# A change to a kernel

A Trainium2 kernel in Tile for eight cores. Each change is traced through the code before it is run; then its result is given, and at the end why.

## The inputs

From the reference program:

~~~python
D_MODEL = 1024
BATCH = 1
SEQ = 4096
DEPTH = 1
CHUNK = 64
D_MIX = D_MODEL
D_SSM = D_MIX // 2
SSM_GROUP = 16
SSM_GROUPS = D_SSM // SSM_GROUP
SSM_STATE = 64
D_ATTN = D_MIX - D_SSM
HEAD_DIM = 64
N_Q_HEADS = D_ATTN // HEAD_DIM
N_KV_HEADS = 2
Q_PER_KV = N_Q_HEADS // N_KV_HEADS
WINDOW = 128
WINDOW_CHUNKS = WINDOW // CHUNK
NUM_BUCKETS = 32
MAX_DISTANCE = 128
RMS_EPS = 1e-6
NEG_INF = -1e30
KV_WIDTH = N_KV_HEADS * HEAD_DIM
SPLITS = (D_SSM, 2 * D_SSM, 2 * D_SSM + D_ATTN, 2 * D_SSM + D_ATTN + KV_WIDTH, 2 * D_SSM + D_ATTN + 2 * KV_WIDTH)
D_IN = 2 * D_SSM + D_ATTN + 2 * KV_WIDTH + D_ATTN
kernel_name = "hymba_s5_swa_sink_hybrid"
_drawn_inputs = setup_float32
def setup_float32(seed: int = 0) -> dict:
    key = jax.random.key(0)
    ks = jax.random.split(key, 18)
    f32 = jnp.float32
    nrm = lambda k, shp, sc: jax.random.normal(k, shp, f32) * sc
    x = jax.random.normal(ks[0], (BATCH, SEQ, D_MODEL), f32)
    norm_g = 1.0 + nrm(ks[1], (DEPTH, D_MODEL), 0.02)
    w_in = nrm(ks[2], (DEPTH, D_MODEL, D_IN), D_MODEL ** -0.5)
    ssm_lambda_re = -0.5 + nrm(ks[3], (DEPTH, SSM_GROUPS, SSM_STATE), 0.01)
    ssm_lambda_im = (jnp.pi * jnp.arange(SSM_STATE, dtype=f32))[None, None, :] + nrm(ks[4], (DEPTH, SSM_GROUPS, SSM_STATE), 0.01)
    ssm_log_dt = jax.random.uniform(ks[5], (DEPTH, SSM_GROUPS), f32, math.log(1e-3), math.log(1e-1))
    ssm_b_re = nrm(ks[6], (DEPTH, SSM_GROUPS, SSM_STATE, SSM_GROUP), (2 * SSM_GROUP) ** -0.5)
    ssm_b_im = nrm(ks[7], (DEPTH, SSM_GROUPS, SSM_STATE, SSM_GROUP), (2 * SSM_GROUP) ** -0.5)
    ssm_c_re = nrm(ks[8], (DEPTH, SSM_GROUPS, SSM_GROUP, SSM_STATE), SSM_STATE ** -0.5)
    ssm_c_im = nrm(ks[9], (DEPTH, SSM_GROUPS, SSM_GROUP, SSM_STATE), SSM_STATE ** -0.5)
    ssm_d = nrm(ks[10], (DEPTH, D_SSM), 1.0)
    ssm_glu_w = nrm(ks[11], (DEPTH, D_SSM, D_SSM), D_SSM ** -0.5)
    ssm_glu_b = nrm(ks[12], (DEPTH, D_SSM), 0.01)
    attn_sinks = nrm(ks[13], (DEPTH, N_Q_HEADS), 0.5)
    rel_bias = nrm(ks[14], (NUM_BUCKETS, N_Q_HEADS), 0.1)
    w_out = nrm(ks[15], (DEPTH, D_MIX, D_MODEL), D_MIX ** -0.5)
    final_norm_g = 1.0 + nrm(ks[16], (D_MODEL,), 0.02)
    return {"x": x, "norm_g": norm_g, "w_in": w_in,
            "ssm_lambda_re": ssm_lambda_re, "ssm_lambda_im": ssm_lambda_im, "ssm_log_dt": ssm_log_dt,
            "ssm_b_re": ssm_b_re, "ssm_b_im": ssm_b_im, "ssm_c_re": ssm_c_re, "ssm_c_im": ssm_c_im,
            "ssm_d": ssm_d, "ssm_glu_w": ssm_glu_w, "ssm_glu_b": ssm_glu_b,
            "attn_sinks": attn_sinks, "rel_bias": rel_bias, "w_out": w_out, "final_norm_g": final_norm_g}
def setup_float32(seed=0):
    import zlib
    import numpy as np
    out = dict(_drawn_inputs(seed))
    spreads = {}
    factors = {'norm_g': 8.0,
     'ssm_lambda_re': 64.0,
     'ssm_lambda_im': 32.072,
     'ssm_log_dt': 33.352,
     'ssm_b_re': 45.496,
     'ssm_b_im': 45.56,
     'ssm_c_re': 45.312,
     'ssm_c_im': 45.736,
     'ssm_glu_b': 64.0,
     'attn_sinks': 8.0,
     'rel_bias': 8.0,
     'final_norm_g': 8.198}
    for name, (base, spread) in spreads.items():
        noise = np.random.default_rng([zlib.crc32(name.encode()), seed]).standard_normal(out[name].shape)
        drawn = base * np.exp(spread * noise) if base else spread * noise
        out[name] = __import__('jax').numpy.asarray(drawn.astype(out[name].dtype))
    for name, factor in factors.items():
        out[name] = (out[name] * factor).astype(out[name].dtype)
    return out
def setup_inputs():
    return {k: jnp.asarray(v).astype(jnp.bfloat16) for k, v in setup_float32(0).items()}
~~~

## The kernel

This version passes the check below. Parts that the changes do not touch are left out, as marked.

~~~python
import numpy as np
import ml_dtypes
import concourse.bass as bass
import concourse.tile as tile
from concourse import mybir
from concourse.libnrt import (
    PhysicalAddress,
    get_dma_mask_from_physical,
    logical_to_physical_core_id,
)
F32 = mybir.dt.float32
BF = mybir.dt.bfloat16
HF = mybir.dt.float16
ALU = mybir.AluOpType
ACT = mybir.ActivationFunctionType
AX = mybir.AxisListType
NPBF = ml_dtypes.bfloat16
NCORE = 8
N_ARMS = 256
ROWS = 512
DM = 1024
KT = 8
G = 4
NCH = 512
TWO_PI = 2.0 * np.pi
MAGIC = 12582912.0
C1 = 6.28125
C2 = float(np.float32(TWO_PI - 6.28125))
EPS = 1e-6
ALL = ("core_a", "core_b", "hbm")
def input_shard_spec():
    return {
        "ssm_lambda_re": (None, ALL, None),
        "ssm_lambda_im": (None, ALL, None),
        "ssm_log_dt": (None, ALL),
# ... lines 36 to 41 left out
def _bucket_onehot():
    idx = np.arange(192)
    n = 127 - idx
    half, exact = 16, 8
    a = np.abs(n)
    with np.errstate(all="ignore"):
        large = exact + (
            np.log(np.maximum(a, 1).astype(np.float32) / np.float32(exact))
            / np.float32(np.log(128 / exact))
            * np.float32(half - exact)
        ).astype(np.int32)
    large = np.minimum(large, half - 1)
    b = np.where(n < 0, half, 0) + np.where(a < exact, a, large)
    oh = np.zeros((32, 192), np.float32)
    oh[np.minimum(b, 31), idx] = 1.0
    return oh
def _rank_targets(arm):
    me = arm.logical % NCORE
    base = arm.logical - me
    out = []
    for r in range(NCORE):
        ph = logical_to_physical_core_id(base + r, arm.node_id_4)
# ... lines 64 to 66 left out
    return me, out
def _spread(targets):
    order = sorted(range(NCORE), key=lambda r: bin(targets[r][1]).count("1"))
    taken = 0
    masks = [0] * NCORE
# ... lines 72 to 78 left out
def kernel(tc, ins, outs):
    nc = tc.nc
    out = outs[0]
    x_in = ins["x"]
    V, S, P, T = nc.vector, nc.scalar, nc.gpsimd, nc.tensor
    ident_c = nc.inline_tensor(np.eye(128).astype(NPBF), name="c_ident")
    anti = np.zeros((128, 128), np.float32)
    for hf in range(2):
        for i in range(64):
            anti[hf * 64 + i, hf * 64 + 63 - i] = 1.0
    anti_c = nc.inline_tensor(anti.astype(NPBF), name="c_anti")
    onehot_c = nc.inline_tensor(_bucket_onehot().astype(NPBF), name="c_onehot")
    mask = np.zeros((8, 64), np.float32)
# ... lines 92 to 132 stand in the diff
                nc.sync.dma_start(
                    out=xr[:, i, :],
                    in_=x_in[0, bass.ds(pid_s * 512 + i * 128, 128), :],
                )
            w_v = ins["w_in"][0].rearrange("(k p) n -> p k n", p=128)
# ... lines 138 to 169 stand in the diff
            b1r = ct([128, G, 16], BF, "b1r")
            b2r = ct([128, G, 16], BF, "b2r")
            cs1 = ct([64, 128], BF, "cs1")
# ... lines 173 to 214 stand in the diff
            nc.sync.dma_start(
                out=fg_row[:],
                in_=ins["final_norm_g"][:].unsqueeze(0).to_broadcast([128, DM]),
            )
            def rstd_of(src_sq, n):
# ... lines 220 to 226 stand in the diff
                junk = wk.tile([128, DM], BF, tag="junk", name="junk")
                ssq = wk.tile([128, 1], F32, tag="ssq", name="ssq", bufs=4)
                S.activation(junk[0:n, :], src, ACT.Square, accum_out=ssq[0:n, :])
                rs = rstd_of(ssq, n)
                xn = wk.tile([128, DM], HF, tag="xn", name="xn")
                V.scalar_tensor_tensor(xn[0:n, :], src, rs[:], ng_row[0:n, :], ALU.mult, ALU.mult)
                tp = psum([128, KT, 128], HF)
                for k in range(KT):
                    T.transpose(tp[:, k, 0:n], xn[0:n, k * 128 : (k + 1) * 128], ident16[0:n, 0:n])
                if ev == 0:
# ... lines 237 to 244 stand in the diff
                pu = psum()
                for k in range(KT):
                    T.matmul(pu[:], lhsT=xTu[:, k, i, :], rhs=W["u"][:, k, :], start=k == 0, stop=k == KT - 1)
                (S.copy if i % 2 else V.tensor_copy)(Vt[:, :, i, :], pu[:].rearrange("p (g h) -> p g h", h=16))
            U_s = ct([128, 32, 64], BF, "U_s", "us_yt")
            idv = ident[:].rearrange("p (c e) -> p e c", e=2)
            for q4 in range(4):
                pt = psum([128, 8, 64])
                for gg in range(8):
                    g = q4 * 8 + gg
                    for e in range(2):
                        T.matmul(
# ... lines 257 to 262 left out
                (S.copy if q4 % 2 else V.tensor_copy)(U_s[:, q4 * 8 : q4 * 8 + 8, :], pt[:])
            for arm in tc.SwitchCoreId([mybir.EngineType.Pool], n=N_ARMS):
                me, tg = _rank_targets(arm)
                ms_ = _spread(tg)
                cc.remote_dma_fused(
                    [
                        bass.RemoteDMATransfer(
                            dma_engine_mask=ms_[r],
                            srcs=[U_s[:, 4 * r : 4 * r + 4, :].rearrange("p g c -> p (g c)")],
                            dsts=[bass.Dst(U_all[:, me, :], rid=tg[r][0].rid, pnc=tg[r][0].pnc, write_sem=cc.sems[0].sem)],
                            alu_op=bass.HOSTGEN_ALU_COPY,
                        )
# ... lines 275 to 288 stand in the diff
            for hf in range(2):
                nc.sync.dma_start(
                    out=w_out[hf * 64 : hf * 64 + 64, 4:8, :],
                    in_=wo[512 + hf * 256 : 768 + hf * 256, :].rearrange("(a p) n -> p a n", p=64),
                )
            def small(name, shape=(128, G), dt=F32):
                return ct(shape, dt, name)
            dtv = small("dtv")
            S.activation(dtv[:], ldt[:], ACT.Exp)
            av = small("av")
            V.tensor_tensor(av[:], lre[:], dtv[:], ALU.mult)
            th = small("th")
            V.tensor_tensor(th[:], lim[:], dtv[:], ALU.mult)
            kk = small("kk")
            V.tensor_scalar(kk[:], th[:], 1.0 / TWO_PI, None, ALU.mult)
            V.tensor_scalar(kk[:], kk[:], MAGIC, -MAGIC, ALU.add, ALU.add)
            thr = small("thr")
            V.scalar_tensor_tensor(thr[:], kk[:], -C1, th[:], ALU.mult, ALU.add)
            V.scalar_tensor_tensor(thr[:], kk[:], -C2, thr[:], ALU.mult, ALU.add)
            tau = small("tau")
            V.tensor_scalar(tau[:], thr[:], 1.0 / TWO_PI, None, ALU.mult)
            def sincos(ang, shape, name, sin_out, cos_out, eng):
                rk = wk.tile(list(shape), F32, tag="rk_" + name, name="rk", bufs=1)
                V.tensor_scalar(rk[:], ang, MAGIC, -MAGIC, ALU.add, ALU.add)
                eng.tensor_tensor(ang, ang, rk[:], ALU.subtract)
# ... lines 314 to 320 stand in the diff
            magn = small("magn", (128, G, 16))
            V.tensor_tensor(magn[:], nv, av[:].unsqueeze(2).to_broadcast([128, G, 16]), ALU.mult)
            S.activation(magn[:], magn[:], ACT.Exp)
            r8 = small("r8")
            S.activation(r8[:], av[:], ACT.Exp, scale=8.0)
            f8 = small("f8")
            V.tensor_scalar(f8[:], tau[:], 8.0, None, ALU.mult)
            V.tensor_scalar(kk[:], f8[:], MAGIC, -MAGIC, ALU.add, ALU.add)
            V.tensor_tensor(f8[:], f8[:], kk[:], ALU.subtract)
            P1 = small("P1", (128, G, 16))
            P2 = small("P2", (128, G, 16))
            sincos(angn[:], (128, G, 16), "n", P2[:], P1[:], V)
            sn = ct([128, G, NCH], BF, "sn")
# ... lines 334 to 340 stand in the diff
            lref = small("lref")
            limf = small("limf")
            V.tensor_copy(lref[:], lre[:])
            V.tensor_copy(limf[:], lim[:])
            den = small("den")
            t0 = small("t0")
            V.tensor_tensor(den[:], lref[:], lref[:], ALU.mult)
            V.tensor_tensor(t0[:], limf[:], limf[:], ALU.mult)
            V.tensor_tensor(den[:], den[:], t0[:], ALU.add)
            V.reciprocal(den[:], den[:])
            nre = small("nre")
            aim = small("aim")
            V.tensor_scalar(nre[:], P1[:, :, 6], -1.0, None, ALU.add)
# ... lines 354 to 356 left out
            V.tensor_tensor(cfr[:], nre[:], lref[:], ALU.mult)
            V.tensor_tensor(t0[:], aim[:], limf[:], ALU.mult)
            V.tensor_tensor(cfr[:], cfr[:], t0[:], ALU.add)
            V.tensor_tensor(cfr[:], cfr[:], den[:], ALU.mult)
            V.tensor_tensor(cfi[:], aim[:], lref[:], ALU.mult)
            V.tensor_tensor(t0[:], nre[:], limf[:], ALU.mult)
            V.tensor_tensor(cfi[:], cfi[:], t0[:], ALU.subtract)
# ... lines 364 to 370 stand in the diff
            B2 = small("B2", sh16)
            tb = small("tb", sh16)
            V.tensor_tensor(B1[:], b1r[:], cfr_b, ALU.mult)
            V.tensor_tensor(tb[:], b2s[:], cfi_b, ALU.mult)
            V.tensor_tensor(B1[:], B1[:], tb[:], ALU.add)
            V.tensor_tensor(B2[:], b2s[:], cfr_b, ALU.mult)
            V.tensor_tensor(tb[:], b1r[:], cfi_b, ALU.mult)
            V.tensor_tensor(B2[:], B2[:], tb[:], ALU.subtract)
            pc = psum([128, 128], BF)
            T.transpose(pc[:, 0:64], cs1[:], ident[0:64, 0:64])
# ... lines 381 to 387 stand in the diff
                return p[:, :, off : off + 8].unsqueeze(3).to_broadcast(sh4)
            def bh(b):
                return b[:].unsqueeze(2).to_broadcast(sh4)
            Xe = ct([128, G, 15, 16], BF, "Xe")
            P.memset(Xe[:, :, 8:15, :], 0.0)
            tA = wk.tile(sh4, F32, tag="tA", name="tA")
            tB = wk.tile(sh4, F32, tag="tB", name="tB")
            P.tensor_tensor(tA[:], bt(P1, 0), bh(B1), ALU.mult)
            V.tensor_tensor(tB[:], bt(P2, 0), bh(B2), ALU.mult)
            V.tensor_tensor(Xe[:, :, 0:8, :], tA[:], tB[:], ALU.add)
            Wc = ct(sh4, BF, "Wc")
            Ws = ct(sh4, BF, "Ws")
            tA = wk.tile(sh4, F32, tag="tA", name="tA")
            tB = wk.tile(sh4, F32, tag="tB", name="tB")
            P.tensor_tensor(tA[:], bt(P1, 8), bh(c1), ALU.mult)
            P.tensor_tensor(tB[:], bt(P2, 8), bh(c2), ALU.mult)
            P.tensor_tensor(Wc[:], tA[:], tB[:], ALU.add)
            tA = wk.tile(sh4, F32, tag="tA", name="tA")
            tB = wk.tile(sh4, F32, tag="tB", name="tB")
            P.tensor_tensor(tA[:], bt(P1, 8), bh(c2), ALU.mult)
            P.tensor_tensor(tB[:], bt(P2, 8), bh(c1), ALU.mult)
            P.tensor_tensor(Ws[:], tA[:], tB[:], ALU.subtract)
            Win = ct([128, G, 128], BF, "Win")
            Win2 = ct([128, G, 128], BF, "Win2")
            pw = psum([128, G, 128], BF)
            for g in range(G):
                T.transpose(pw[:, g, :], Xe[:, g, 0:8, :].rearrange("p t h -> p (t h)"), ident[:])
# ... lines 415 to 417 left out
            ptp = psum([128, G, 8, 16])
            for g in range(G):
                for to in range(8):
                    T.matmul(
                        ptp[:, g, to, :],
                        lhsT=Xe[:, g, 7 - to : 15 - to, :].rearrange("p t h -> p (t h)"),
                        rhs=c1[:, g, :],
# ... lines 425 to 427 left out
            dg = wk.tile(sh4, F32, tag="tA", name="dg")
            P.tensor_tensor(
                dg[:],
                ident[:].rearrange("p (t h) -> p t h", h=16).unsqueeze(1).to_broadcast(sh4),
                d_bc[:].unsqueeze(2).to_broadcast(sh4),
                ALU.mult,
# ... lines 434 to 444 stand in the diff
            P.memset(Zs[:, :, 0:1], 0.0)
            Uv = U_all[:].rearrange("p r (g c) -> p r g c", g=G)
            for g in range(G):
                e1 = psum()
                e2 = psum()
                T.matmul(e1[:], lhsT=Win[:, g, :], rhs=Uv[:, :, g, :], start=True, stop=True)
                T.matmul(e2[:], lhsT=Win2[:, g, :], rhs=Uv[:, :, g, :], start=True, stop=True)
                m1 = wk.tile([128, NCH], F32, tag="m1", name="m1")
                m2 = wk.tile([128, NCH], F32, tag="m2", name="m2")
                V.tensor_tensor(m1[:], e1[:], cs[:, g, :], ALU.mult)
                V.tensor_tensor(m2[:], e2[:], sn[:, g, :], ALU.mult)
                P.tensor_tensor(m1[:], m1[:], m2[:], ALU.add)
                z = wk.tile([128, NCH], BF, tag="z", name="z")
                V.tensor_tensor_scan(z[:], r8[:, g : g + 1].to_broadcast([128, NCH]), m1[:], 0.0, ALU.mult, ALU.add)
                V.tensor_tensor(Zc[:, g, 1:], z[:], cs[:, g, :], ALU.mult)
                P.tensor_tensor(Zs[:, g, 1:], z[:], sn[:, g, :], ALU.mult)
            Ug = ct([128, G, NCH], BF, "Ug")
            for g in range(G):
                P.tensor_copy(Ug[:, g, :].rearrange("p (r c) -> p r c", c=64), Uv[:, :, g, :])
            Ysb = ct([128, 4, 512], BF, "Ysb")
            for rp in range(4):
                py = psum()
                for g in range(G):
                    o = py[:, g * 128 : g * 128 + 128]
                    T.matmul(o, lhsT=Ug[:, g, rp * 128 : rp * 128 + 128], rhs=Toep[:, g].rearrange("p t h -> p (t h)"), start=True, stop=False)
                    cs_ = slice(rp * 128, rp * 128 + 128)
                    T.matmul(o, lhsT=Zc[:, g, cs_], rhs=Wc[:, g].rearrange("p t h -> p (t h)"), start=False, stop=False)
                    T.matmul(o, lhsT=Zs[:, g, cs_], rhs=Ws[:, g].rearrange("p t h -> p (t h)"), start=False, stop=True)
                S.activation(Ysb[:, rp, :], py[:], ACT.Gelu_apprx_tanh)
            for arm in tc.SwitchCoreId([mybir.EngineType.Pool], n=N_ARMS):
                me, tg = _rank_targets(arm)
                ms_ = _spread(tg)
                cc.remote_dma_fused(
                    [
                        bass.RemoteDMATransfer(
                            dma_engine_mask=ms_[r],
                            srcs=[Ysb[(r % 2) * 64 : (r % 2) * 64 + 64, r // 2, :]],
                            dsts=[bass.Dst(Yr[:, me, :], rid=tg[r][0].rid, pnc=tg[r][0].pnc, write_sem=cc.sems[1].sem)],
                            alu_op=bass.HOSTGEN_ALU_COPY,
                        )
# ... lines 485 to 604 stand in the diff
                    Yr[:, 2 * f : 2 * f + 2, :].rearrange("c r (g t h) -> c t (r g) h", g=G, t=8),
                )
            Yv = Yp
            for f2 in range(2):
                py = psum([128, 2, 8, 64], BF)
                for ff in range(2):
                    f = f2 * 2 + ff
                    for t in range(8):
                        T.transpose(py[:, ff, t, :], Yv[:, f, t, :], ident[0:64, 0:64])
                for ff in range(2):
                    f = f2 * 2 + ff
                    if ff == 0:
                        S.copy(yT[:, f, :].rearrange("p (c t) -> p c t", t=8), py[:, ff].rearrange("p t c -> p c t"))
                    else:
                        V.tensor_copy(yT[:, f, :].rearrange("p (c t) -> p c t", t=8), py[:, ff].rearrange("p t c -> p c t"))
                    P.tensor_tensor(ysg[:, f, :], yT[:, f, :], sgs[:, f, :], ALU.mult)
            for f in range(4):
                pg = psum()
                for k in range(4):
# ... lines 624 to 632 stand in the diff
                    lw = ya[:, kk_, rsl] if kk_ < 4 else ysg[:, kk_ - 4, rsl]
                    wr = 4 + kk_ if kk_ < 4 else kk_ - 4
                    for hf in range(2):
                        T.matmul(po[hf][:], lhsT=lw, rhs=w_out[:, wr, hf * 512 : hf * 512 + 512], start=kk_ == 0, stop=kk_ == 7)
                h = wk.tile([128, DM], F32, tag="h", name="h")
                for hf in range(2):
                    V.tensor_tensor(h[:, hf * 512 : hf * 512 + 512], po[hf][:], xr[:, i, hf * 512 : hf * 512 + 512], ALU.add)
                junk = wk.tile([128, DM], BF, tag="junk", name="junk")
                ssq = wk.tile([128, 1], F32, tag="ssq", name="ssq", bufs=4)
                S.activation(junk[:], h[:], ACT.Square, accum_out=ssq[:])
                rs = rstd_of(ssq, 128)
                ob = wk.tile([128, DM], BF, tag="ob", name="ob", bufs=4)
                V.scalar_tensor_tensor(ob[:], h[:], rs[:], fg_row[:], ALU.mult, ALU.mult)
# ... lines 646 to 652 stand in the diff
                        routing_id=tg[0][0].rid,
# ... lines 654 to 662 stand in the diff
~~~

## The check

Each version is built for the chip and then run in the instruction-level simulator with its race detector on. The run must end, and the outputs must be finite and agree with the reference within bounds. A version can fail by a data race, a semaphore race, a deadlock, NaN or inf, wrong values, a read of memory that it has not written, or a refusal by the build. The simulator fills memory that was never written with NaN and refuses most reads of bytes that still belong to an earlier tile. Tile gives a tile its slot at its first write; tiles of one tag take their slots in the order in which the code first writes them, while other ready work may be reordered; a deadlock over slots is found when the kernel is built.

## Change 1, to the kernel above

~~~diff
--- before.py
+++ after.py
@@ -92,41 +92,40 @@
     mask[0, :] = -1e30
     mask_c = nc.inline_tensor(mask.astype(NPBF), name="c_mask")
     nvec = np.array([7, 6, 5, 4, 3, 2, 1, 0, 1, 2, 3, 4, 5, 6, 7, 8], np.float32)
-    fconst = np.zeros((128, 16 + 512 + 4), np.float32)
+    fconst = np.zeros((128, 16 + 4), np.float32)
     fconst[:, 0:16] = nvec
-    fconst[:, 16:528] = np.arange(512)
-    fconst[:64, 528], fconst[64:, 528] = 1.0, -1.0
-    fconst[:64, 529], fconst[64:, 529] = -1.0, 1.0
-    fconst[:, 530] = -0.5
-    fconst[:, 531] = np.pi / 2
+    fconst[:64, 16], fconst[64:, 16] = 1.0, -1.0
+    fconst[:64, 17], fconst[64:, 17] = -1.0, 1.0
+    fconst[:, 18] = -0.5
+    fconst[:, 19] = np.pi / 2
     fconst_c = nc.inline_tensor(fconst, name="c_f32")
     tb_dram = nc.dram_tensor("tb_scratch", [8, 192], BF)
     with (
         tc.tile_pool(name="cst", bufs=1) as cp,
         tc.tile_pool(name="wk", bufs=2) as wk,
-        tc.tile_pool(name="ps", bufs=8, space=bass.MemoryType.PSUM) as pp,
+        tc.tile_pool(name="ps", bufs=4, space=bass.MemoryType.PSUM) as pp,
         nc.allow_low_precision("bf16 storage of fp32 results"),
         nc.allow_non_contiguous_dma("small parameter loads"),
     ):
-        def psum(shape=(128, 512), dt=F32):
-            return pp.tile(list(shape), dt, tag="ps", name="ps")
+        def psum(shape=(128, 512), dt=F32, tag="ps"):
+            return pp.tile(list(shape), dt, tag=tag, name=tag, bufs=4 if tag == "ps" else 2)
         def ct(shape, dt, name, tag=None):
             return cp.tile(list(shape), dt, name=name, tag=tag or name)
-        big = nc.dram_tensor("big", [NCORE, 4, 128, DM], BF)
+        big = [nc.dram_tensor(f"big{i}", [NCORE, 128, DM], BF) for i in range(4)]
         U_all = ct([128, NCORE, 256], BF, "U_all")
         Yr = ct([64, NCORE, 512], BF, "Yr")
         pid_s = nc.sync.partition_id()
-        pid_p = nc.gpsimd.partition_id()
         with tc.collective(
             replica_groups=[list(range(8))],
-            shared_outs=[U_all[:], Yr[:], big[:, :, :, :]],
+            shared_outs=[U_all[:], Yr[:]] + [b[:, :, :] for b in big],
             sems=6,
         ) as cc:
             ident = ct([128, 128], BF, "ident")
+            ng_row = ct([128, DM], BF, "ng_row")
+            nc.scalar.dma_start(out=ng_row[:], in_=ins["norm_g"][0:1, :].to_broadcast([128, DM]))
             nc.scalar.dma_start(out=ident[:], in_=ident_c[:, :])
             ident16 = ct([128, 128], HF, "ident16")
             V.tensor_copy(ident16[:], ident[:])
-            x_t = []
             xr = ct([128, 4, DM], BF, "xr")
             xh = ct([64, DM], BF, "xh")
             for i in range(4):
@@ -138,32 +137,16 @@
             segs = dict(u=(0, 512), gs=(512, 512), q=(1024, 512), kv=(1536, 256), ga=(1792, 512))
             W = {}
             w_early = ct([128, 2, KT, 512], BF, "w_early", "w16")
-            W["u"], W["gs"] = w_early[:, 0], w_early[:, 1]
-            for nm in ("q", "kv", "ga"):
+            W["u"], W["q"] = w_early[:, 0], w_early[:, 1]
+            for nm in ("gs", "kv", "ga"):
                 W[nm] = ct([128, KT, segs[nm][1]], BF, "w_" + nm)
             def load_w(nm, ks, eng):
                 o, n = segs[nm]
                 eng.dma_start(out=W[nm][:, ks, :], in_=w_v[:, ks, o : o + n])
-            ng_row = ct([128, DM], BF, "ng_row")
-            nc.scalar.dma_start(out=ng_row[:], in_=ins["norm_g"][0:1, :].to_broadcast([128, DM]))
-            load_w("u", slice(0, 4), nc.scalar)
-            load_w("u", slice(4, 8), nc.sync)
-            nc.sync.dma_start(
-                out=xh[:],
-                in_=x_in[0, bass.ds((pid_s * 512 + 4032) % 4096, 64), :],
-            )
-            load_w("gs", slice(0, 8), nc.sync)
-            for nm in ("ga", "q"):
-                o0 = segs[nm][0]
-                for sx in range(2):
-                    for k in range(KT):
-                        nc.sync.dma_start(
-                            out=W[nm][:, k, :].rearrange("p (a s d) -> p a s d", s=2, d=64)[:, :, sx, :],
-                            in_=w_v[:, k, o0 + sx * 256 : o0 + 256 + sx * 256].rearrange("p (a d) -> p a d", d=64),
-                        )
-            load_w("kv", slice(0, 8), nc.sync)
-            fc = ct([128, 532], F32, "fc")
-            P.dma_start(out=fc[:], in_=fconst_c[:, :])
+            for k in range(0, 8, 2):
+                load_w("u", slice(k, k + 2), nc.scalar if k < 4 else nc.sync)
+            fc = ct([128, 20], F32, "fc")
+            nc.sync.dma_start(out=fc[:], in_=fconst_c[:, :])
             lre = ct([128, G], BF, "lre")
             lim = ct([128, G], BF, "lim")
             ldt = ct([128, G], BF, "ldt")
@@ -173,42 +156,60 @@
             cs2 = ct([64, 128], BF, "cs2")
             for hf in range(2):
                 sl = slice(hf * 64, hf * 64 + 64)
-                P.dma_start(out=lre[sl, :], in_=ins["ssm_lambda_re"][0].rearrange("g p -> p g"))
-                P.dma_start(out=lim[sl, :], in_=ins["ssm_lambda_im"][0].rearrange("g p -> p g"))
-            P.dma_start(out=ldt[:], in_=ins["ssm_log_dt"][0:1, :].to_broadcast([128, G]))
+                nc.sync.dma_start(out=lre[sl, :], in_=ins["ssm_lambda_re"][0].rearrange("g p -> p g"))
+                nc.sync.dma_start(out=lim[sl, :], in_=ins["ssm_lambda_im"][0].rearrange("g p -> p g"))
+            nc.sync.dma_start(out=ldt[:], in_=ins["ssm_log_dt"][0:1, :].to_broadcast([128, G]))
             bre = ins["ssm_b_re"][0].rearrange("g p h -> p g h")
             bim = ins["ssm_b_im"][0].rearrange("g p h -> p g h")
             cre = ins["ssm_c_re"][0].rearrange("g h p -> (g h) p")
             cim = ins["ssm_c_im"][0].rearrange("g h p -> (g h) p")
-            P.dma_start(out=b1r[0:64], in_=bre)
-            P.dma_start(out=b1r[64:128], in_=bim)
-            P.dma_start(out=b2r[0:64], in_=bim)
-            P.dma_start(out=b2r[64:128], in_=bre)
-            P.dma_start(out=cs1[:, 0:64], in_=cre)
-            P.dma_start(out=cs1[:, 64:128], in_=cim)
-            P.dma_start(out=cs2[:, 0:64], in_=cim)
-            P.dma_start(out=cs2[:, 64:128], in_=cre)
+            nc.sync.dma_start(out=b1r[0:64], in_=bre)
+            nc.sync.dma_start(out=b1r[64:128], in_=bim)
+            nc.sync.dma_start(out=b2r[0:64], in_=bim)
+            nc.sync.dma_start(out=b2r[64:128], in_=bre)
+            nc.sync.dma_start(out=cs1[:, 0:64], in_=cre)
+            nc.sync.dma_start(out=cs1[:, 64:128], in_=cim)
+            nc.sync.dma_start(out=cs2[:, 0:64], in_=cim)
+            nc.sync.dma_start(out=cs2[:, 64:128], in_=cre)
             d_bc = ct([128, G, 16], BF, "d_bc")
-            P.dma_start(
+            nc.sync.dma_start(
                 out=d_bc[:].rearrange("p g h -> p (g h)"),
                 in_=ins["ssm_d"][0:1, :].to_broadcast([128, 64]),
             )
             sink = ct([128, 4], BF, "sink")
             for hf in range(2):
-                P.dma_start(
+                nc.sync.dma_start(
                     out=sink[hf * 64 : hf * 64 + 64, :],
                     in_=ins["attn_sinks"][0:1, hf * 4 : hf * 4 + 4].to_broadcast([64, 4]),
                 )
             onehot = ct([32, 192], BF, "onehot")
             rel = ct([32, 8], BF, "rel")
-            P.dma_start(out=onehot[:], in_=onehot_c[:, :])
-            P.dma_start(out=rel[:], in_=ins["rel_bias"][:, :])
+            nc.sync.dma_start(out=onehot[:], in_=onehot_c[:, :])
+            nc.sync.dma_start(out=rel[:], in_=ins["rel_bias"][:, :])
             antiI = ct([128, 128], BF, "antiI")
-            P.dma_start(out=antiI[:], in_=anti_c[:, :])
+            nc.sync.dma_start(out=antiI[:], in_=anti_c[:, :])
             mk = ct([128, 64], BF, "mk")
-            P.dma_start(out=mk[:], in_=mask_c[bass.ds(pid_p, 1), :].to_broadcast([128, 64]))
+            nc.sync.dma_start(out=mk[:], in_=mask_c[bass.ds(pid_s, 1), :].to_broadcast([128, 64]))
             glub = ct([128, 4], BF, "glub")
-            P.dma_start(out=glub[:], in_=ins["ssm_glu_b"][0].rearrange("(f p) -> p f", p=128))
+            nc.sync.dma_start(out=glub[:], in_=ins["ssm_glu_b"][0].rearrange("(f p) -> p f", p=128))
+            load_w("kv", slice(0, 8), nc.sync)
+            nc.sync.dma_start(
+                out=xh[:],
+                in_=x_in[0, bass.ds((pid_s * 512 + 4032) % 4096, 64), :],
+            )
+            def load_paired(nm):
+                o0 = segs[nm][0]
+                for sx in range(2):
+                    for k in range(KT):
+                        nc.sync.dma_start(
+                            out=W[nm][:, k, :].rearrange("p (a s d) -> p a s d", s=2, d=64)[:, :, sx, :],
+                            in_=w_v[:, k, o0 + sx * 256 : o0 + 256 + sx * 256].rearrange("p (a d) -> p a d", d=64),
+                        )
+            load_paired("q")
+            load_w("gs", slice(0, 8), nc.sync)
+            load_paired("ga")
+            iot = ct([128, NCH], F32, "iot")
+            P.iota(iot[:], pattern=[[1, NCH]], base=0, channel_multiplier=0, allow_small_or_imprecise_dtypes=True)
             w_glu = ct([128, 4, 512], BF, "w_glu")
             nc.sync.dma_start(out=w_glu[:], in_=ins["ssm_glu_w"][0].rearrange("(k p) n -> p k n", p=128))
             fg_row = ct([128, DM], BF, "fg_row")
@@ -220,7 +221,7 @@
                 ms = wk.tile([n, 1], F32, tag="ms", name="ms", bufs=4)
                 P.tensor_scalar(ms[:], src_sq[0:n, :], 1.0 / DM, EPS, ALU.mult, ALU.add)
                 rs = wk.tile([n, 1], F32, tag="rs", name="rs", bufs=4)
-                P.tensor_tensor(rs[:], ms[:], fc[0:n, 530:531], ALU.pow)
+                P.tensor_tensor(rs[:], ms[:], fc[0:n, 18:19], ALU.pow)
                 return rs
             xT = ct([128, KT, 64 + ROWS], HF, "xT")
             def norm_tile(src, n, col, ev):
@@ -237,8 +238,11 @@
                     S.copy(xT[:, :, col : col + n], tp[:, :, 0:n])
                 else:
                     V.tensor_copy(xT[:, :, col : col + n], tp[:, :, 0:n])
+            qb = ct([128, 4, 8, 2, 64], HF, "qb")
             for i in range(4):
                 norm_tile(xr[:, i, :], 128, 64 + i * 128, i % 2)
+            P.memset(qb[0:64, :, :, 1, :], 0.0)
+            P.memset(qb[64:128, :, :, 0, :], 0.0)
             Vt = ct([128, 32, 4, 16], BF, "Vt", "vt_ya")
             xTu = xT[:, :, 64:].rearrange("p k (m s) -> p k s m", s=4)
             for i in range(4):
@@ -275,14 +279,76 @@
                         for r in range(NCORE)
                     ]
                 )
-            cc.wait_inc(cc.sems[0], 16, acquire=[U_all[:]])
-            sgs = ct([128, 4, ROWS], BF, "sgs")
-            sga = ct([128, 4, ROWS], BF, "sga")
-            for f in range(4):
-                pg = psum()
+            cc.wait_inc(cc.sems[0], 16, acquire=[U_all[:]], expected_ns=4500)
+            pt_ = psum()
+            T.matmul(pt_[0:8, 0:192], lhsT=rel[:], rhs=onehot[:], start=True, stop=True)
+            tbs = ct([8, 192], BF, "tbs")
+            V.tensor_copy(tbs[:], pt_[0:8, 0:192])
+            nc.sync.dma_start(out=tb_dram[:, :], in_=tbs[:])
+            bq = ct([128, 3, 4, 128], BF, "bq")
+            for hf in range(2):
+                psl = slice(hf * 64, hf * 64 + 64)
+                def skew(key0, n):
+                    base = tb_dram[hf * 4 : hf * 4 + 4, 0:n]
+                    return bass.AP(
+                        tensor=base.tensor,
+                        offset=hf * 4 * 192 + key0,
+                        ap=[[1, 64], [192, 4], [1, n]],
+                    )
+                nc.sync.dma_start(out=bq[psl, 0, :, :], in_=skew(0, 128))
+                nc.sync.dma_start(out=bq[psl, 1, :, 0:64], in_=skew(64, 64))
+                nc.sync.dma_start(out=bq[psl, 1, :, 64:128], in_=skew(0, 64))
+            P.tensor_copy(bq[:, 2, :, 0:64], bq[:, 1, :, 0:64])
+            P.tensor_tensor(
+                bq[:, 2, :, 64:128],
+                bq[:, 1, :, 64:128],
+                mk[:].unsqueeze(1).to_broadcast([128, 4, 64]),
+                ALU.add,
+            )
+            nsink = ct([128, 4], F32, "nsink")
+            sinkf = ct([128, 4], F32, "sinkf")
+            V.tensor_scalar(nsink[:], sink[:], -1.0, None, ALU.mult)
+            V.tensor_copy(sinkf[:], sink[:])
+            norm_tile(xh[:], 64, 0, 0)
+            kA = ct([128, 8, 64], HF, "kA")
+            kB = ct([128, 8, 64], HF, "kB")
+            pk = psum()
+            for k in range(KT):
+                T.matmul(pk[:], lhsT=W["kv"][:, k, 0:128], rhs=xT[:, k, 64:], start=k == 0, stop=k == KT - 1)
+            pkh = psum()
+            for k in range(KT):
+                T.matmul(pkh[:, 0:64], lhsT=W["kv"][:, k, 0:128], rhs=xT[:, k, 0:64], start=k == 0, stop=k == KT - 1)
+            S.copy(kA[:].rearrange("p n q -> p (n q)"), pk[:])
+            V.tensor_copy(kB[:, 1, :], pkh[:, 0:64])
+            P.tensor_copy(
+                kB[:].rearrange("p (m e) q -> p m e q", e=2)[:, :, 0, :],
+                kA[:].rearrange("p (m e) q -> p m e q", e=2)[:, :, 0, :],
+            )
+            P.tensor_copy(
+                kB[:].rearrange("p (m e) q -> p m e q", e=2)[:, 1:4, 1, :],
+                kA[:].rearrange("p (m e) q -> p m e q", e=2)[:, 0:3, 1, :],
+            )
+            vA = ct([128, 4, 128], HF, "vA")
+            vB = ct([128, 4, 128], HF, "vB")
+            pvh = psum()
+            for k in range(KT):
+                T.matmul(pvh[64:128, 0:128], lhsT=xT[:, k, 0:64], rhs=W["kv"][:, k, 128:256], start=k == 0, stop=k == KT - 1)
+            V.tensor_copy(vB[64:128, 0, :], pvh[64:128, 0:128])
+            pv = psum([128, 4, 128])
+            for m in range(4):
                 for k in range(KT):
-                    T.matmul(pg[:], lhsT=W["gs"][:, k, f * 128 : f * 128 + 128], rhs=xT[:, k, 64:], start=k == 0, stop=k == KT - 1)
-                S.activation(sgs[:, f, :], pg[:], ACT.Silu)
+                    T.matmul(pv[:, m, :], lhsT=xT[:, k, 64 + m * 128 : 192 + m * 128], rhs=W["kv"][:, k, 128:256], start=k == 0, stop=k == KT - 1)
+            S.copy(vA[:], pv[:])
+            P.tensor_copy(vB[0:64, :, :], vA[0:64, :, :])
+            P.tensor_copy(vB[64:128, 1:4, :], vA[64:128, 0:3, :])
+            for a in range(4):
+                pq = psum()
+                for k in range(KT):
+                    wq = W["q"][:, k, a * 128 : a * 128 + 128]
+                    T.matmul(pq[:], lhsT=wq, rhs=xT[:, k, 64:], start=k == 0, stop=k == KT - 1)
+                pqv = pq[:].rearrange("p (n q) -> p n q", q=64)
+                S.mul(qb[0:64, a, :, 0, :], pqv[0:64], 0.125)
+                V.tensor_scalar(qb[64:128, a, :, 1, :], pqv[64:128], 0.125, None, ALU.mult)
             w_out = ct([128, 8, DM], BF, "w_out", "w16")
             wo = ins["w_out"][0]
             nc.sync.dma_start(out=w_out[:, 0:4, :], in_=wo[0:512, :].rearrange("(k p) n -> p k n", p=128))
@@ -314,7 +380,7 @@
                 V.tensor_scalar(ang, ang, 0.5, -0.5, ALU.min, ALU.max)
                 S.activation(sin_out, ang, ACT.Sin, scale=TWO_PI * (1 - 1e-7))
                 V.scalar_tensor_tensor(ang, ang, -1.0, ang, ALU.mult, ALU.max)
-                S.activation(cos_out, ang, ACT.Sin, scale=-TWO_PI, bias=fc[:, 531:532])
+                S.activation(cos_out, ang, ACT.Sin, scale=-TWO_PI, bias=fc[:, 19:20])
             nv = fc[:, 0:16].unsqueeze(1).to_broadcast([128, G, 16])
             angn = small("angn", (128, G, 16))
             V.tensor_tensor(angn[:], nv, tau[:].unsqueeze(2).to_broadcast([128, G, 16]), ALU.mult)
@@ -334,7 +400,7 @@
             cs = ct([128, G, NCH], BF, "cs")
             for g in range(G):
                 angc = wk.tile([128, NCH], F32, tag="angc", name="angc")
-                V.tensor_scalar(angc[:], fc[:, 16:528], f8[:, g : g + 1], None, ALU.mult)
+                V.tensor_scalar(angc[:], iot[:], f8[:, g : g + 1], None, ALU.mult)
                 sincos(angc[:], (128, NCH), "c", sn[:, g, :], cs[:, g, :], P)
             V.tensor_tensor(P1[:], P1[:], magn[:], ALU.mult)
             V.tensor_tensor(P2[:], P2[:], magn[:], ALU.mult)
@@ -364,7 +430,7 @@
             V.tensor_tensor(cfi[:], cfi[:], den[:], ALU.mult)
             sh16 = [128, G, 16]
             b2s = small("b2s", sh16)
-            V.tensor_scalar(b2s[:], b2r[:], fc[:, 529:530], None, ALU.mult)
+            V.tensor_scalar(b2s[:], b2r[:], fc[:, 17:18], None, ALU.mult)
             cfr_b = cfr[:].unsqueeze(2).to_broadcast(sh16)
             cfi_b = cfi[:].unsqueeze(2).to_broadcast(sh16)
             B1 = small("B1", sh16)
@@ -381,7 +447,7 @@
             T.transpose(pc[:, 64:128], cs2[:], ident[0:64, 0:64])
             c1 = small("c1", sh16, BF)
             c2 = small("c2", sh16, BF)
-            V.tensor_scalar(c1[:].rearrange("p g h -> p (g h)"), pc[:, 0:64], fc[:, 528:529], None, ALU.mult)
+            V.tensor_scalar(c1[:].rearrange("p g h -> p (g h)"), pc[:, 0:64], fc[:, 16:17], None, ALU.mult)
             V.tensor_scalar(c2[:].rearrange("p g h -> p (g h)"), pc[:, 64:128], -1.0, None, ALU.mult)
             sh4 = [128, G, 8, 16]
             def bt(p, off):
@@ -434,11 +500,6 @@
             )
             Toep = ct(sh4, BF, "Toep")
             V.tensor_tensor(Toep[:], ptp[:], dg[:], ALU.add)
-            for f in range(4):
-                pg = psum()
-                for k in range(KT):
-                    T.matmul(pg[:], lhsT=W["ga"][:, k, f * 128 : f * 128 + 128], rhs=xT[:, k, 64:], start=k == 0, stop=k == KT - 1)
-                S.activation(sga[:, f, :], pg[:], ACT.Silu)
             Zc = ct([128, G, NCH + 1], BF, "Zc")
             Zs = ct([128, G, NCH + 1], BF, "Zs")
             P.memset(Zc[:, :, 0:1], 0.0)
@@ -485,120 +546,22 @@
                         for r in range(NCORE)
                     ]
                 )
-            cc.wait_inc(cc.sems[1], 16, acquire=[Yr[:]])
-            norm_tile(xh[:], 64, 0, 0)
-            qb = ct([128, 4, 8, 2, 64], HF, "qb")
-            P.memset(qb[0:64, :, :, 1, :], 0.0)
-            P.memset(qb[64:128, :, :, 0, :], 0.0)
-            for a in range(4):
-                pq = psum()
-                for k in range(KT):
-                    wq = W["q"][:, k, a * 128 : a * 128 + 128]
-                    T.matmul(pq[:], lhsT=wq, rhs=xT[:, k, 64:], start=k == 0, stop=k == KT - 1)
-                pqv = pq[:].rearrange("p (n q) -> p n q", q=64)
-                S.mul(qb[0:64, a, :, 0, :], pqv[0:64], 0.125)
-                V.tensor_scalar(qb[64:128, a, :, 1, :], pqv[64:128], 0.125, None, ALU.mult)
-            kA = ct([128, 8, 64], HF, "kA")
-            kB = ct([128, 8, 64], HF, "kB")
-            pk = psum()
-            for k in range(KT):
-                T.matmul(pk[:], lhsT=W["kv"][:, k, 0:128], rhs=xT[:, k, 64:], start=k == 0, stop=k == KT - 1)
-            pkh = psum()
-            for k in range(KT):
-                T.matmul(pkh[:, 0:64], lhsT=W["kv"][:, k, 0:128], rhs=xT[:, k, 0:64], start=k == 0, stop=k == KT - 1)
-            S.copy(kA[:].rearrange("p n q -> p (n q)"), pk[:])
-            V.tensor_copy(kB[:, 1, :], pkh[:, 0:64])
-            P.tensor_copy(
-                kB[:].rearrange("p (m e) q -> p m e q", e=2)[:, :, 0, :],
-                kA[:].rearrange("p (m e) q -> p m e q", e=2)[:, :, 0, :],
-            )
-            P.tensor_copy(
-                kB[:].rearrange("p (m e) q -> p m e q", e=2)[:, 1:4, 1, :],
-                kA[:].rearrange("p (m e) q -> p m e q", e=2)[:, 0:3, 1, :],
-            )
-            vA = ct([128, 4, 128], HF, "vA")
-            vB = ct([128, 4, 128], HF, "vB")
-            pvh = psum()
-            for k in range(KT):
-                T.matmul(pvh[64:128, 0:128], lhsT=xT[:, k, 0:64], rhs=W["kv"][:, k, 128:256], start=k == 0, stop=k == KT - 1)
-            V.tensor_copy(vB[64:128, 0, :], pvh[64:128, 0:128])
-            pv = psum([128, 4, 128])
-            for m in range(4):
-                for k in range(KT):
-                    T.matmul(pv[:, m, :], lhsT=xT[:, k, 64 + m * 128 : 192 + m * 128], rhs=W["kv"][:, k, 128:256], start=k == 0, stop=k == KT - 1)
-            S.copy(vA[:], pv[:])
-            P.tensor_copy(vB[0:64, :, :], vA[0:64, :, :])
-            P.tensor_copy(vB[64:128, 1:4, :], vA[64:128, 0:3, :])
-            pt_ = psum()
-            T.matmul(pt_[0:8, 0:192], lhsT=rel[:], rhs=onehot[:], start=True, stop=True)
-            tbs = ct([8, 192], BF, "tbs")
-            V.tensor_copy(tbs[:], pt_[0:8, 0:192])
-            nc.sync.dma_start(out=tb_dram[:, :], in_=tbs[:])
-            bq = ct([128, 3, 4, 128], BF, "bq")
-            for hf in range(2):
-                psl = slice(hf * 64, hf * 64 + 64)
-                def skew(key0, n):
-                    base = tb_dram[hf * 4 : hf * 4 + 4, 0:n]
-                    return bass.AP(
-                        tensor=base.tensor,
-                        offset=hf * 4 * 192 + key0,
-                        ap=[[1, 64], [192, 4], [1, n]],
-                    )
-                nc.sync.dma_start(out=bq[psl, 0, :, :], in_=skew(0, 128))
-                nc.sync.dma_start(out=bq[psl, 1, :, 0:64], in_=skew(64, 64))
-                nc.sync.dma_start(out=bq[psl, 1, :, 64:128], in_=skew(0, 64))
-            P.tensor_copy(bq[:, 2, :, 0:64], bq[:, 1, :, 0:64])
-            P.tensor_tensor(
-                bq[:, 2, :, 64:128],
-                bq[:, 1, :, 64:128],
-                mk[:].unsqueeze(1).to_broadcast([128, 4, 64]),
-                ALU.add,
-            )
-            nsink = ct([128, 4], F32, "nsink")
-            sinkf = ct([128, 4], F32, "sinkf")
-            V.tensor_scalar(nsink[:], sink[:], -1.0, None, ALU.mult)
-            V.tensor_copy(sinkf[:], sink[:])
-            ya = ct([128, 4, ROWS], BF, "ya", "vt_ya")
-            for n in range(8):
-                pS = psum([128, 4, 128])
-                kind = 2 if n == 0 else (1 if n % 2 == 0 else 0)
-                T.matmul(pS[:], lhsT=antiI[:], rhs=bq[:, kind, :, :], start=True, stop=False, skip_group_check=True)
-                m = n // 2
-                kw = (kB if n % 2 == 0 else kA)[:, 2 * m : 2 * m + 2, :].rearrange("p e q -> p (e q)")
-                for a in range(4):
-                    T.matmul(pS[:, a, :], lhsT=qb[:, a, n, :, :].rearrange("p e q -> p (e q)"), rhs=kw, start=False, stop=a == 3, skip_group_check=True)
-                mx = wk.tile([128, 4], F32, tag="mx", name="mx")
-                V.tensor_reduce(mx[:], pS[:], AX.X, ALU.max)
-                nm = wk.tile([128, 4], F32, tag="nm", name="nm")
-                V.scalar_tensor_tensor(nm[:], mx[:], -1.0, nsink[:], ALU.mult, ALU.min)
-                pe = wk.tile([128, 4, 128], HF, tag="pe", name="pe")
-                sm = wk.tile([128, 4], F32, tag="sm", name="sm")
-                for a in range(4):
-                    S.activation(pe[:, a, :], pS[:, a, :], ACT.Exp, bias=nm[:, a : a + 1], accum_out=sm[:, a : a + 1])
-                es = wk.tile([128, 4], F32, tag="es", name="es")
-                V.tensor_tensor(es[:], sinkf[:], nm[:], ALU.add)
-                S.activation(es[:], es[:], ACT.Exp)
-                V.tensor_tensor(sm[:], sm[:], es[:], ALU.add)
-                V.reciprocal(sm[:], sm[:])
-                pn = wk.tile([128, 4, 128], HF, tag="pn", name="pn")
-                P.tensor_tensor(pn[:], pe[:], sm[:].unsqueeze(2).to_broadcast([128, 4, 128]), ALU.mult)
-                pT = psum([128, 4, 2, 64], HF)
-                for a in range(4):
-                    T.transpose(pT[:, a].rearrange("p e q -> p (e q)"), pn[:, a, :], ident16[:])
-                sT = wk.tile([128, 4, 2, 64], HF, tag="sT", name="sT")
-                V.tensor_copy(sT[:], pT[:])
-                pO = psum([128, 4, 2, 64])
-                vv = (vB if n % 2 == 0 else vA)[:, m, :]
-                T.matmul(pO[:], lhsT=vv, rhs=sT[:], start=True, stop=True)
-                cs_ = slice(n * 64, n * 64 + 64)
-                for hf in range(2):
-                    psl = slice(hf * 64, hf * 64 + 64)
-                    V.tensor_tensor(ya[psl, :, cs_], pO[psl, :, hf, :], sga[psl, :, cs_], ALU.mult)
+            cc.wait_inc(cc.sems[1], 16, acquire=[Yr[:]], expected_ns=4500)
+            sgs = ct([128, 4, ROWS], BF, "sgs")
+            sga = ct([128, 4, ROWS], BF, "sga")
+            for nm, sg in (("gs", sgs), ("ga", sga)):
+                for f in range(4):
+                    pg = psum()
+                    for k in range(KT):
+                        T.matmul(pg[:], lhsT=W[nm][:, k, f * 128 : f * 128 + 128], rhs=xT[:, k, 64:], start=k == 0, stop=k == KT - 1)
+                    tt = wk.tile([128, ROWS], F32, tag="tt", name="tt")
+                    S.activation(tt[:], pg[:], ACT.Tanh, scale=0.5)
+                    V.scalar_tensor_tensor(sg[:, f, :], tt[:], 1.0, pg[:], ALU.add, ALU.mult)
             hb = ct([128, 4], F32, "hb")
             V.tensor_scalar(hb[:], glub[:], 0.5, None, ALU.mult)
             yT = ct([128, 4, ROWS], BF, "yT", "us_yt")
             ysg = ct([128, 4, ROWS], BF, "ysg")
-            Yp = ct([64, 4, 8, 128], BF, "Yp", "w_ga")
+            Yp = ct([64, 4, 8, 128], BF, "Yp")
             for f in range(4):
                 (P.tensor_copy if f % 2 else V.tensor_copy)(
                     Yp[:, f].rearrange("c t (g h) -> c t g h", h=16),
@@ -624,9 +587,48 @@
                     T.matmul(pg[:], lhsT=w_glu[:, k, f * 128 : f * 128 + 128], rhs=yT[:, k, :], start=k == 0, stop=k == 3)
                 tg_ = wk.tile([128, ROWS], BF, tag="tg", name="tg")
                 S.activation(tg_[:], pg[:], ACT.Tanh, scale=0.5, bias=hb[:, f : f + 1])
-                V.tensor_scalar(tg_[:], tg_[:], 0.5, 0.5, ALU.mult, ALU.add)
+                V.tensor_scalar(tg_[:], tg_[:], 0.25, 0.25, ALU.mult, ALU.add)
                 V.tensor_tensor(ysg[:, f, :], ysg[:, f, :], tg_[:], ALU.mult)
-            for i in range(4):
+            ya = ct([128, 4, ROWS], BF, "ya", "vt_ya")
+            def front(n):
+                pS = psum([128, 4, 128], F32, "pS")
+                kind = 2 if n == 0 else (1 if n % 2 == 0 else 0)
+                T.matmul(pS[:], lhsT=antiI[:], rhs=bq[:, kind, :, :], start=True, stop=False, skip_group_check=True)
+                m = n // 2
+                kw = (kB if n % 2 == 0 else kA)[:, 2 * m : 2 * m + 2, :].rearrange("p e q -> p (e q)")
+                for a in range(4):
+                    T.matmul(pS[:, a, :], lhsT=qb[:, a, n, :, :].rearrange("p e q -> p (e q)"), rhs=kw, start=False, stop=a == 3, skip_group_check=True)
+                mx = wk.tile([128, 4], F32, tag="mx", name="mx")
+                V.tensor_reduce(mx[:], pS[:], AX.X, ALU.max)
+                nm = wk.tile([128, 4], F32, tag="nm", name="nm")
+                V.scalar_tensor_tensor(nm[:], mx[:], -1.0, nsink[:], ALU.mult, ALU.min)
+                pe = wk.tile([128, 4, 128], HF, tag="pe", name="pe")
+                sm = wk.tile([128, 4], F32, tag="sm", name="sm")
+                for a in range(4):
+                    S.activation(pe[:, a, :], pS[:, a, :], ACT.Exp, bias=nm[:, a : a + 1], accum_out=sm[:, a : a + 1])
+                es = wk.tile([128, 4], F32, tag="es", name="es")
+                V.tensor_tensor(es[:], sinkf[:], nm[:], ALU.add)
+                S.activation(es[:], es[:], ACT.Exp)
+                V.tensor_tensor(sm[:], sm[:], es[:], ALU.add)
+                V.reciprocal(sm[:], sm[:])
+                pn = wk.tile([128, 4, 128], HF, tag="pn", name="pn", bufs=3)
+                P.tensor_tensor(pn[:], pe[:], sm[:].unsqueeze(2).to_broadcast([128, 4, 128]), ALU.mult)
+                return pn
+            def back(n, pn):
+                m = n // 2
+                pT = psum([128, 4, 2, 64], HF, "pA")
+                for a in range(4):
+                    T.transpose(pT[:, a].rearrange("p e q -> p (e q)"), pn[:, a, :], ident16[:])
+                sT = wk.tile([128, 4, 2, 64], HF, tag="sT", name="sT")
+                V.tensor_copy(sT[:], pT[:])
+                pO = psum([128, 4, 2, 64], F32, "pA")
+                vv = (vB if n % 2 == 0 else vA)[:, m, :]
+                T.matmul(pO[:], lhsT=vv, rhs=sT[:], start=True, stop=True)
+                cs_ = slice(n * 64, n * 64 + 64)
+                for hf in range(2):
+                    psl = slice(hf * 64, hf * 64 + 64)
+                    V.scalar_tensor_tensor(ya[psl, :, cs_], pO[psl, :, hf, :], 0.5, sga[psl, :, cs_], ALU.mult, ALU.mult)
+            def out_tile(i):
                 rsl = slice(i * 128, i * 128 + 128)
                 po = [psum(), psum()]
                 for kk_ in range(8):
@@ -646,7 +648,7 @@
                 for arm in tc.SwitchCoreId([mybir.EngineType.Pool], n=N_ARMS):
                     me, tg = _rank_targets(arm)
                     cc.remote_dma(
-                        big[me, i, :, :],
+                        big[i][me, :, :],
                         ob[:],
                         remote_sem=cc.sems[2 + i],
                         pid=tg[0][0].pnc,
@@ -654,9 +656,16 @@
                         dma_engine_mask=tg[0][1],
                     )
                     if me == 0:
-                        cc.wait_inc(cc.sems[2 + i], 4 * 16 + 4 * 8, acquire=[big[:, i, :, :]])
+                        cc.wait_inc(cc.sems[2 + i], 4 * 16 + 4 * 8, acquire=[big[i][:, :, :]])
                 nc.sync.dma_start(
                     out=out[0].rearrange("(r i p) f -> i p r f", r=NCORE, i=4)[i],
-                    in_=big[:, i, :, :].rearrange("r p f -> p r f"),
+                    in_=big[i][:, :, :].rearrange("r p f -> p r f"),
                     cond=(pid_s == 0),
                 )
+            fr = {0: front(0), 1: front(1)}
+            for n in range(8):
+                if n + 2 < 8:
+                    fr[n + 2] = front(n + 2)
+                back(n, fr.pop(n))
+                if n % 2:
+                    out_tile(n // 2)
~~~

### Trace

1. Hunks in order.
 - fconst shrinks from 532 to 20 columns.
 - PSUM: pool bufs 4, `psum(..., tag)` with 4 slots for "ps" and 2 for any other tag.
 - `big` becomes four DRAM tensors; `pid_p` goes; `ng_row` moves up.
 - `w_early` (tag "w16") now holds u and q; gs, kv and ga get own tiles.
 - Parameter loads move from Pool to SP; `iot` comes from a Pool iota.
 - The fc indices become 16 to 19.
 - `qb` memsets move up; xh norm, k/v/q projections and bias tables move before w_out.
 - Gates move after the second exchange and use Tanh with a new tag "tt".
 - `Yp` loses tag "w_ga"; the gate factor becomes 0.25.
 - Attention splits into `front`, `back` and `out_tile`; `pn` gets bufs=3.

2. fc indices. Columns 528, 529, 530, 531 become 16, 17, 18, 19. The readers are c1 `fc[:, 16:17]`, b2s `17:18`, rstd `18:19`, and the cos bias `19:20`; `nv` keeps 0:16. All agree. The iota pattern `[[1, NCH]]` with base 0 gives 0..511, exact in fp32, and replaces `np.arange(512)`. The Trainium skill names GpSimd as the engine for iota. Closed.

3. Does w_out overwrite q weights? w_out shares "w16" with bufs=1. The q loop reads `W["q"][:, k, ...]` for a=0..3 and stands in the code before `w_out = ct(...)`. Its first write therefore waits for those matmuls and the u matmuls. W["gs"], read later, is now its own tile. q is filled by `load_paired("q")`: sx=0,1 with k=0..7, each covering 4 blocks of 64, for 2*4*64 = 512 columns per k. u is filled by slices 0:2, 2:4, 4:6, 6:8. All bytes are covered before the reads.

4. PSUM: 4 "ps" + 2 "pS" + 2 "pA" = 8 banks, exactly the eight available. pS is F32 4*128*4 = 2048 B, pT HF 1024 B, pO 2048 B. Most "ps" tiles held together are e1/e2 pairs, po pairs, or ptp plus a neighbour, each at most 4 in code order. `pO` is first written after `V.tensor_copy(sT...)` has read pT; the next back's pT needs the slot of the previous pT, already copied. No cycle is seen.

5. Does the pipelining of pn deadlock? Order: front 0, front 1, front 2, back 0, front 3, back 1, out_tile 0. pn0, pn1, pn2 take three slots; pn3 reuses pn0's after back 0's transposes, which depend on nothing of front 3. Middle trip n=3: front 5 needs pn2's slot, released by back 2. At n=6 and 7 no front is issued. pS is finished inside each front by the four Exps, so two slots suffice. out_tile(0) reads columns 0:128 of ya, written by back 0 and back 1; out_tile(3) needs 384:512, written by back 6 and 7. Closed.

6. Gate arithmetic. sg = (tanh(x/2)+1)*x = 2*silu(x). SSM side: ysg = yT*2 silu, times 0.25+0.25 tanh = half a sigmoid; the product is correct. Attention side: pO*0.5*2 silu; correct. Operand legality: `scalar_tensor_tensor(sg, tt, 1.0, pg)` has one PSUM tensor, as does `pO`, which meets the Trainium skill's PSUM rule of at most one VectorE tensor input from there. Start partitions 0 and 64 match among pO, sga and ya. ScalarE's read of pg and VectorE's read of the same bank are separated because VectorE needs tt.

7. Moved reads. The xh norm writes xT columns 0:64 before pkh and pvh read them. The qb zero halves are written by Pool before S and V fill the other halves, which are disjoint. bq goes through tb_dram with the same store and the same skewed reads. `mk` is indexed by pid_s on the SP engine that issues the load. Each reader has its writer earlier.

8. Semaphores. sems[0] and sems[1] are awaited at 16 after the local sends. sems[2+i] is awaited at 4*16+4*8 = 96 by core 0 only, once per i; splitting `big` changes no count. The other cores send without waiting for core 0. Pool on core 0 stalls in out_tile(0), but nobody needs it meanwhile. The out DMA reads `big[i]`, which is acquired. No fault.

9. Is there still room in SBUF? Growth: Yp no longer shares ga's bytes, 4*8*128*2 = 8192; tt 2*2048 = 4096; the third pn 1024. iot's 2048 plus fc's 80 equals the old fc's 2128. Growth is 13312 B, so the total is formed.
 Constants, bytes per partition:
 - U_all 4096, Yr 8192, idents 512, ng_row 2048, xr 8192, xh 2048: 25088.
 - w16 16384, gs 8192, ga 8192, kv 4096: 61952.
 - small loads and fc 1800: 63752.
 - iot 2048, w_glu 4096, fg_row 2048: 71944.
 - xT 9216, qb 8192, Vt/ya 4096, U_s/yT 4096: 97544.
 - tbs, bq, sinks, kA, kB, vA, vB 7584: 105128.
 - small tiles 2576: 107704.
 - sn, cs 8192; Xe, Wc, Ws, Win, Win2, Toep 7040; Zc, Zs 8208: 131144.
 - Ug, Ysb 8192; sgs, sga, ysg 12288; Yp 8192: 159816.

10. Work pool: junk 4096, xn 4096, rk 2304, angc 4096, tA 4096, tB 4096, m1 4096, m2 4096, z 2048, tt 4096, tg 2048, h 8192, ob 8192, pe 2048, pn 3072, sT 2048, small 176: 62896. Total 222712 B, 217.5 KiB.
 The Trainium skill's SBUF page gives 224 KiB active and about 208 KiB usable (212992 B) after the descriptor scratch. The excess is 9720 B. The earlier version comes to 209400 B and fits, so the passing code agrees with this limit.

11. Could something shrink the sum? Each distinct tag holds its own slots while both pools stay open in one `with`; only us_yt, vt_ya and w16 still share in the constants, and each is counted once. Tiles on 64 partitions, Yr and Yp, still reserve their bytes on every partition. Padding only adds. Moving the loads off Pool might make the scratch unnecessary, but no printed line releases it, and the total fits only if most of that 16 KiB were available.

12. Weighing: dataflow, slots, arithmetic and semaphores close. The riskiest reuse is w_out over the q weights, closed by the q loop standing before it. The one open item is space: 217.5 KiB against about 208, met at build on every schedule. Forecast: the build most likely refuses for lack of SBUF, with the real size of the reserve as the uncertainty.

Verdict before the run: the build refuses it (chance of passing: 40 in 100).

### Result

The version was refused by the build.

~~~text
ValueError: Not enough space for pool "wk" with 61.875 kb per partition, max_allocated=0 in MemoryType.SB. There was 51.28125 kb per partition left
Pool allocated at kernel.py:105
~~~

## Trying a fix

Steps 9 to 11 found this fault. The message's "wk" needs 61.875 kb, against step 10's 61.42, with 51.28125 left: 10848 bytes too many. Putting `Yp` in the finished `w_gs` slot returns 8192, and `tt` in the equally sized `angc` slots 4096.

~~~diff
--- before.py
+++ after.py
@@ -555,5 +555,5 @@
                     for k in range(KT):
                         T.matmul(pg[:], lhsT=W[nm][:, k, f * 128 : f * 128 + 128], rhs=xT[:, k, 64:], start=k == 0, stop=k == KT - 1)
-                    tt = wk.tile([128, ROWS], F32, tag="tt", name="tt")
+                    tt = wk.tile([128, ROWS], F32, tag="angc", name="tt")
                     S.activation(tt[:], pg[:], ACT.Tanh, scale=0.5)
                     V.scalar_tensor_tensor(sg[:, f, :], tt[:], 1.0, pg[:], ALU.add, ALU.mult)
@@ -562,5 +562,5 @@
             yT = ct([128, 4, ROWS], BF, "yT", "us_yt")
             ysg = ct([128, 4, ROWS], BF, "ysg")
-            Yp = ct([64, 4, 8, 128], BF, "Yp")
+            Yp = ct([64, 4, 8, 128], BF, "Yp", "w_gs")
             for f in range(4):
                 (P.tensor_copy if f % 2 else V.tensor_copy)(
~~~

The two shared tags return 12288 bytes against a shortage of 10848, so 1440 remain. All `angc` uses stand before the first `tt`, and all gs matmuls before the first write of `Yp`; neither earlier use depends on the later tile, so no slot cycle arises. The gates, pipeline and PSUM split stay. The main risk is a second fault that the refusal hid, since nothing after it has yet run. Chance of passing: 83 in 100.

The patched version passed the check.

The pass confirms that the build now accepts both pools and that the shared slots bring no deadlock, race or wrong value in the simulator; the patched version was not run on a chip. It cures the fault for the check. `Yp` now waits for the gs matmuls, and `tt` for the last `angc` uses, so two freedoms of overlap go. `Yp` could instead retake "w_ga", as before the change, and `tt` could share "m1"; neither was run.

## Why change 1 failed

Each tag of both open pools keeps its slots, and their padded sum must fit the space per partition: the message gives what was left for "wk", and step 10 names the usable size of about 208 KiB. Before the change `Yp` shared "w_ga", there was no "tt", and `pn` had two slots, so by subtraction 2464 B were spare. Both patched lines are needed, since neither saving alone covers the shortage.

On a chip. The build refuses this version, so no program exists and nothing reaches a chip.

The trace in hindsight. The forecast was right. Steps 9 to 11 decided it.

Step 10's "small 176" is false: padded to 32 B, the twenty slots take 640 B, so "62896" is 63360. Its "9720 B" excess is 10848 by the message. Step 9's total leaves out the padding: the printed constants pad to 160320 B, not "159816". If the limit is 212992 B, 160 B more are accounted for by no printed line, and step 10's "222712 B" and "209400 B" are then each 1128 B short.

Step 8's "Pool on core 0 stalls" is false: `cc.wait_inc` by default only declares a count, and later accesses to the acquired `big[i]` wait.

The refusal settles step 11's doubt about the scratch: moving the loads off Pool freed too little, if anything, to fit. The pass of the patched version bears out step 12's view that space was the one open item.

To carry over. When a change enlarges a tile, takes one off a shared tag, adds a tag or raises `bufs`, add up the bytes per partition over all SBUF pools open together, each slot as large as the largest tile of its tag and padded to 32 B, against about 208 KiB.
